# A change to a kernel

A Trainium2 kernel in Tile for eight cores. Each change is traced through the code before it is run; then its result is given, and at the end why.

## The inputs

From the reference program:

~~~python
D_MODEL = 2048
BATCH = 1
SEQ = 512
DEPTH = 1
CHUNK = 64
D_MIX = D_MODEL
SB_WIDTH = D_MIX // 2
LRU_WIDTH = D_MIX - SB_WIDTH
SB_HEAD_DIM = 128
SB_HEADS = SB_WIDTH // SB_HEAD_DIM
LRU_BLOCKS = 8
LRU_BLOCK_DIM = LRU_WIDTH // LRU_BLOCKS
CONV_WIDTH = 4
LRU_C = 8.0
Q_BLOCK = 128
EPS = 1e-6
D_IN = 4 * SB_WIDTH + 2 * LRU_WIDTH
kernel_name = "hybrid_stickbreaking_rglru_block"
_drawn_inputs = setup_float32
def setup_float32(seed: int = 0) -> dict:
    key = jax.random.key(0)
    ks = jax.random.split(key, 14)
    L = DEPTH
    x = jax.random.normal(ks[0], (BATCH, SEQ, D_MODEL), jnp.float32)
    norm_gain = 1.0 + 0.02 * jax.random.normal(ks[1], (L, D_MODEL), jnp.float32)
    w_in = jax.random.normal(ks[2], (L, D_MODEL, D_IN), jnp.float32) * D_MODEL ** -0.5
    q_norm_gain = 1.0 + 0.02 * jax.random.normal(ks[3], (L, SB_HEAD_DIM), jnp.float32)
    k_norm_gain = 1.0 + 0.02 * jax.random.normal(ks[4], (L, SB_HEAD_DIM), jnp.float32)
    conv_w = jax.random.normal(ks[5], (L, CONV_WIDTH, LRU_WIDTH), jnp.float32) * CONV_WIDTH ** -0.5
    conv_b = 0.01 * jax.random.normal(ks[6], (L, LRU_WIDTH), jnp.float32)
    lru_w_a = jax.random.normal(ks[7], (L, LRU_BLOCKS, LRU_BLOCK_DIM, LRU_BLOCK_DIM), jnp.float32) * LRU_BLOCK_DIM ** -0.5
    lru_b_a = 0.01 * jax.random.normal(ks[8], (L, LRU_WIDTH), jnp.float32)
    lru_w_x = jax.random.normal(ks[9], (L, LRU_BLOCKS, LRU_BLOCK_DIM, LRU_BLOCK_DIM), jnp.float32) * LRU_BLOCK_DIM ** -0.5
    lru_b_x = 0.01 * jax.random.normal(ks[10], (L, LRU_WIDTH), jnp.float32)
    u = jax.random.uniform(ks[11], (L, LRU_WIDTH), jnp.float32, minval=0.9, maxval=0.999)
    s = u ** (1.0 / LRU_C)
    lru_lambda = jnp.log(s) - jnp.log1p(-s)
    w_out = jax.random.normal(ks[12], (L, D_MIX, D_MODEL), jnp.float32) * D_MIX ** -0.5
    return {"x": x, "norm_gain": norm_gain, "w_in": w_in, "q_norm_gain": q_norm_gain,
            "k_norm_gain": k_norm_gain, "conv_w": conv_w, "conv_b": conv_b,
            "lru_w_a": lru_w_a, "lru_b_a": lru_b_a, "lru_w_x": lru_w_x, "lru_b_x": lru_b_x,
            "lru_lambda": lru_lambda, "w_out": w_out}
def setup_float32(seed=0):
    import zlib
    import numpy as np
    out = dict(_drawn_inputs(seed))
    spreads = {}
    factors = {'norm_gain': 5.178,
     'q_norm_gain': 8.0,
     'k_norm_gain': 8.0,
     'conv_b': 8.869,
     'lru_b_a': 64.0,
     'lru_b_x': 64.0}
    for name, (base, spread) in spreads.items():
        noise = np.random.default_rng([zlib.crc32(name.encode()), seed]).standard_normal(out[name].shape)
        drawn = base * np.exp(spread * noise) if base else spread * noise
        out[name] = __import__('jax').numpy.asarray(drawn.astype(out[name].dtype))
    for name, factor in factors.items():
        out[name] = (out[name] * factor).astype(out[name].dtype)
    return out
def setup_inputs():
    return {k: jnp.asarray(v).astype(jnp.bfloat16) for k, v in setup_float32(0).items()}
~~~

## The kernel

This version passes the check below.

~~~python
from concourse import bass, mybir
from concourse.kernels.custom_comms.operand import DstId, remote_transfer
from concourse.libnrt import PhysicalAddress, get_dma_mask_from_physical, logical_to_physical_core_id
BF = mybir.dt.bfloat16
F32 = mybir.dt.float32
ACT = mybir.ActivationFunctionType
ALU = mybir.AluOpType
AX = mybir.AxisListType
SH = ("core_a", "core_b", "hbm")
EPS = 1e-6
NEG = -1.0e30
GROUPS = ((0, 1), (3,), (2,))
SET_EXP_LN = "natural_log_exp_and_others"
SET_TANH = "exp_and_others"
def input_shard_spec():
    return {
        "x": (None, None, SH),
        "norm_gain": (None, SH),
        "w_out": (None, None, SH),
        "conv_w": (None, None, SH),
        "conv_b": (None, SH),
        "lru_w_a": (None, SH, None, None),
        "lru_b_a": (None, SH),
        "lru_w_x": (None, SH, None, None),
        "lru_b_x": (None, SH),
        "lru_lambda": (None, SH),
    }
def to_rank0(arm):
    first = arm.logical - arm.logical % 8
    phys = [logical_to_physical_core_id(first + r, arm.node_id_4, trn_type="TRN2") for r in range(8)]
    assert phys[arm.logical % 8] == arm.pa.phys % 128
    masks = [get_dma_mask_from_physical(p, phys[0]) for p in phys]
    pa = PhysicalAddress.from_phys(phys[0])
    return arm.logical % 8, DstId(rid=pa.rid, pnc=pa.pnc), masks[arm.logical % 8], *(sum(m.bit_count() for m in ms) for ms in (masks[1:4], masks[4:]))
def kernel(tc, ins, outs):
    nc = tc.nc
    with (
        tc.sbuf_pool(name="sb", bufs=1) as sb,
        tc.sbuf_pool(name="wk", bufs=2) as wk,
        tc.psum_pool(name="pd", bufs=4) as pd,
        tc.psum_pool(name="ps", bufs=2) as ps,
    ):
        xT = sb.tile([128, 2, 2, 8, 256], BF, name="xT")
        ssqb = sb.tile([128, 8, 4], F32, name="ssqb")
        al = sb.tile([128, 8, 512], BF, name="al")
        asb = [sb.tile([128, 8, 128 * len(t)], BF, name=f"asb{i}") for i, t in enumerate(GROUPS)]
        og = [sb.tile([128, 8, 256], BF, name=f"og{n}") for n in range(4)]
        shared = [xT[:], ssqb[:], al[:]] + [t[:] for t in asb] + [t[:] for t in og]
        with tc.collective(replica_groups=[list(range(8))], shared_outs=shared, sems=18) as cc:
            with tc.manual_schedule():
                body(tc, nc, ins, outs[0], cc, sb, wk, pd, ps, xT, ssqb, al, asb, og)
def body(tc, nc, ins, out, cc, sb, wk, pd, ps, xT, ssqb, al, asb, og):
    x, w_in, w_out = ins["x"], ins["w_in"], ins["w_out"]
    PAT = "R p f -> S p R f"
    nc.scalar.preload_act_table_set(SET_EXP_LN)
    xs = sb.tile([128, 4, 256], BF, name="xs")
    for h in range(2):
        nc.scalar.dma_start(out=xs[:, 2 * h:2 * h + 2, :], in_=x[0, h * 256:(h + 1) * 256, :].rearrange("(n p) f -> p n f", p=128))
    pid = nc.sync.partition_id()
    wv = w_in[0].rearrange("(r c p) (j h f) -> p c r j h f", p=128, c=2, j=6, f=128)
    wt = {(j, c): sb.tile([128, 8, 128], BF, name=f"w{j}_{c}") for j in (4, 5, 1, 0, 3, 2) for c in range(2)}
    def load_w(j, c, lo=0, hi=8):
        nc.sync.dma_start(out=wt[j, c][:, lo:hi, :], in_=wv[:, c, lo:hi, j, bass.ds(pid, 1), :].rearrange("p r h f -> p r (h f)"))
    load_w(4, 0)
    vecg = sb.tile([2, 128], BF, name="vecg")
    nc.scalar.dma_start(out=vecg[:], in_=ins["norm_gain"][0].rearrange("(k p) -> k p", p=128))
    vec = sb.tile([10, 128], BF, name="vec")
    nc.scalar.dma_start(out=vec[0:4, :], in_=ins["conv_w"][0])
    load_w(5, 0)
    ones = sb.tile([128, 128], BF, name="ones")
    nc.vector.memset(ones[:], 1.0)
    nones = sb.tile([128, 128], BF, name="nones")
    nc.vector.memset(nones[:], -1.0)
    ident = sb.tile([128, 128], BF, name="ident")
    nc.gpsimd.affine_select(out=ident[:], in_=ones[:], compare_op=ALU.is_equal, fill=0.0, base=0, pattern=[[-1, 128]], channel_multiplier=1)
    for i, nm in enumerate(("conv_b", "lru_b_a", "lru_b_x", "lru_lambda", "q_norm_gain", "k_norm_gain")):
        nc.gpsimd.dma_start(out=vec[4 + i:5 + i, :], in_=ins[nm][:, :])
    cst = sb.tile([128, 2], F32, name="cst")
    nc.vector.memset(cst[:, 0:1], EPS)
    nc.vector.memset(cst[:, 1:2], 2.0 ** -62)
    epsc, tiny = cst[:, 0:1], cst[:, 1:2]
    msk = sb.tile([128, 128], BF, name="msk")
    nc.vector.memset(msk[:], 0.0)
    xl = sb.tile([128, 515], F32, name="xl")
    nc.vector.memset(xl[:, 0:3], 0.0)
    identf = sb.tile([128, 128], F32, name="identf")
    nc.vector.tensor_copy(identf[:], ident[:])
    warm = ps.tile([128, 512], F32, name="warm", tag="pj")
    for _ in range(14):
        nc.tensor.matmul(warm[:, 0:128], lhsT=ones[:], rhs=ones[:], start=True, stop=True)
    ptx = [ps.tile([128, 2, 256], BF, name=f"ptx{h}", tag="ms") for h in range(2)]
    pvg = ps.tile([128, 1024], BF, name="pvg", tag="pj")
    def tx(h):
        for c in range(2):
            for m in range(2):
                nc.tensor.transpose(ptx[h][:, c, m * 128:(m + 1) * 128], xs[:, 2 * h + m, c * 128:(c + 1) * 128], ident[:])
    tx(0)
    nc.tensor.transpose(pvg[:, 0:2], vecg[:], ident[0:2, 0:2])
    tx(1)
    vg = sb.tile([128, 2], F32, name="vg")
    nc.vector.tensor_copy(vg[:], pvg[:, 0:2])
    mine = sb.tile([128, 2, 2, 256], BF, name="mine")
    ssq = sb.tile([128, 4], F32, name="ssq")
    junk = sb.tile([128, 256], F32, name="junk")
    for n in range(4):
        nc.scalar.activation(junk[:], xs[:, n, :], ACT.Square, accum_out=ssq[:, n:n + 1])
    for c in range(2):
        for h in range(2):
            nc.vector.tensor_scalar(out=mine[:, c, h, :], in0=ptx[h][:, c, :], scalar1=vg[:, c:c + 1], scalar2=None, op0=ALU.mult)
            if (c, h) == (0, 0):
                nc.vector.memset(wt[4, 1][:, 0, 0:1], 0.0)
                load_w(4, 1)
            i = 2 * c + h
            cc.remote_dma_broadcast_einops(xT[:, c, h], mine[:, c, h, :], remote_sem=cc.sems[i], repeat=PAT)
            cc.wait_inc(cc.sems[i], 16, acquire=[xT[:, c, h]])
        if c == 0:
            cc.remote_dma_broadcast_einops(ssqb[:], ssq[:], remote_sem=cc.sems[4], repeat=PAT)
            cc.wait_inc(cc.sems[4], 16, acquire=[ssqb[:]])
    tri = sb.tile([128, 128], BF, name="tri")
    nc.gpsimd.affine_select(out=tri[:], in_=nones[:], compare_op=ALU.is_gt, fill=0.0, base=0, pattern=[[-1, 128]], channel_multiplier=1)
    nc.gpsimd.affine_select(out=msk[:], in_=msk[:], compare_op=ALU.is_gt, fill=NEG, base=0, pattern=[[1, 128]], channel_multiplier=-1)
    e13 = sb.tile([128, 128], BF, name="e13")
    nc.gpsimd.memset(e13[:], 2.0 ** -13)
    for _ in range(34):
        nc.tensor.matmul(warm[:, 0:128], lhsT=ones[:], rhs=ones[:], start=True, stop=True)
    pxl = [pd.tile([128, 256], F32, name=f"pxl{h}", tag="pd") for h in range(2)]
    pgl = [pd.tile([128, 256], F32, name=f"pgl{h}", tag="pd") for h in range(2)]
    def half(p, j, c, h, rng=range(8)):
        for r in rng:
            nc.tensor.matmul(p[h][:], lhsT=wt[j, c][:, r, :], rhs=xT[:, c, h, r, :], start=(c == 0 and r == 0), stop=(c == 1 and r == 7))
    ms = sb.tile([128, 4], F32, name="ms")
    nc.vector.tensor_reduce(out=ms[:], in_=ssqb[:].rearrange("p r n -> p n r"), axis=AX.X, op=ALU.add)
    nc.vector.memset(wt[5, 1][:, 0, 0:1], 0.0)
    load_w(5, 1, 0, 4)
    load_w(5, 1, 4, 8)
    wa = sb.tile([128, 128], BF, name="wa")
    wx = sb.tile([128, 128], BF, name="wx")
    for j in (1, 0, 3, 2):
        for c in range(2):
            load_w(j, c)
            if (j, c) == (1, 0):
                nc.sync.dma_start(out=wa[:], in_=ins["lru_w_a"][0, 0])
                nc.sync.dma_start(out=wx[:], in_=ins["lru_w_x"][0, 0])
    wo = sb.tile([128, 16, 256], BF, name="wo")
    for lo, hi in ((8, 12), (12, 16), (0, 3), (3, 6), (6, 8)):
        nc.sync.dma_start(out=wo[:, lo:hi, :], in_=w_out[0, 128 * lo:128 * hi, :].rearrange("(k p) f -> p k f", p=128))
    lnm = sb.tile([128, 4], F32, name="lnm")
    nc.scalar.activation(lnm[:], ms[:], ACT.Ln, scale=1.0 / 2048, bias=epsc)
    rs = sb.tile([128, 4], F32, name="rs")
    nc.scalar.activation(rs[:], lnm[:], ACT.Exp, scale=-0.5)
    me = sb.tile([128, 4], F32, name="me")
    nc.vector.tensor_scalar(out=me[:], in0=ms[:], scalar1=1.0 / 2048, scalar2=EPS, op0=ALU.mult, op1=ALU.add)
    drm = sb.tile([128, 4, 128], BF, name="drm")
    drh = sb.tile([128, 4, 128], BF, name="drh")
    drl = sb.tile([128, 4, 128], BF, name="drl")
    for n in range(4):
        nc.vector.tensor_scalar(out=drh[:, n, :], in0=identf[:], scalar1=rs[:, n:n + 1], scalar2=None, op0=ALU.mult)
    for n in range(4):
        nc.vector.scalar_tensor_tensor(out=drl[:, n, :], in0=identf[:], scalar=rs[:, n:n + 1], in1=drh[:, n, :], op0=ALU.mult, op1=ALU.subtract)
    half(pxl, 4, 0, 0)
    half(pgl, 5, 0, 0)
    half(pxl, 4, 0, 1)
    half(pgl, 5, 0, 1)
    pR = ps.tile([128, 512], F32, name="pR", tag="ms")
    for i, d in enumerate((drh, drl)):
        nc.tensor.matmul(pR[:], lhsT=ones[:], rhs=d[:].rearrange("p n f -> p (n f)"), start=(i == 0), stop=(i == 1))
    half(pxl, 4, 1, 0)
    R = sb.tile([128, 512], F32, name="R")
    nc.vector.tensor_copy(R[:], pR[:])
    pvec = ps.tile([128, 1024], BF, name="pvec", tag="ms")
    nc.tensor.transpose(pvec[:, 0:10], vec[:], ident[0:10, 0:10])
    vt = sb.tile([128, 10], F32, name="vt")
    nc.vector.tensor_copy(vt[:], pvec[:, 0:10])
    cw, cb, ba, bx, lam, gq, gk = (vt[:, 0:4], vt[:, 4:5], vt[:, 5:6], vt[:, 6:7], vt[:, 7:8], vt[:, 8:9], vt[:, 9:10])
    half(pxl, 4, 1, 1)
    sc = sb.tile([128, 12], F32, name="sc")
    xc = sb.tile([128, 512], F32, name="xc")
    xcb = sb.tile([128, 512], BF, name="xcb")
    def xl_evac(h):
        nc.vector.tensor_tensor(out=xl[:, 3 + h * 256:259 + h * 256], in0=pxl[h][:], in1=R[:, h * 256:(h + 1) * 256], op=ALU.mult)
    def tap(h, i):
        c = slice(h * 256, h * 256 + 256)
        src = xl[:, h * 256 + i:h * 256 + i + 256]
        if i == 0:
            nc.scalar.activation(xc[:, c], src, ACT.Identity, scale=cw[:, 0:1], bias=cb)
        else:
            nc.vector.scalar_tensor_tensor(out=(xcb if i == 3 else xc)[:, c], in0=src, scalar=cw[:, i:i + 1], in1=xc[:, c], op0=ALU.mult, op1=ALU.add)
    xl_evac(0)
    nc.scalar.activation(sc[:, 0:1], lam, ACT.Abs)
    nc.scalar.activation(sc[:, 1:2], sc[:, 0:1], ACT.Exp, scale=-1.0)
    tap(0, 0)
    nc.scalar.activation(sc[:, 2:3], sc[:, 1:2], ACT.Ln, bias=1.0)
    nc.vector.tensor_scalar(out=sc[:, 8:9], in0=ba, scalar1=0.5, scalar2=None, op0=ALU.mult)
    nc.vector.tensor_scalar(out=sc[:, 9:10], in0=bx, scalar1=0.5, scalar2=None, op0=ALU.mult)
    nc.vector.tensor_scalar(out=sc[:, 3:4], in0=lam, scalar1=-1.0, scalar2=0.0, op0=ALU.mult, op1=ALU.max)
    nc.vector.tensor_scalar(out=sc[:, 10:11], in0=gq, scalar1=128 ** -0.5, scalar2=None, op0=ALU.mult)
    tap(0, 1)
    xl_evac(1)
    tap(1, 0)
    nc.scalar.preload_act_table_set(SET_TANH)
    tap(0, 2)
    tap(0, 3)
    for i in range(1, 4):
        tap(1, i)
    for rs_ in (range(0, 4), range(4, 8)):
        half(pgl, 5, 1, 0, rs_)
        half(pgl, 5, 1, 1, rs_)
    nc.vector.tensor_add(sc[:, 4:5], sc[:, 3:4], sc[:, 2:3])
    for n in range(3):
        nc.vector.tensor_scalar(out=sc[:, 5 + n:6 + n], in0=sc[:, 4:5], scalar1=(-4.0, -8.0, 4.0)[n], scalar2=None, op0=ALU.mult)
    gl = sb.tile([128, 512], F32, name="gl")
    for h in range(2):
        nc.vector.tensor_tensor(out=gl[:, h * 256:(h + 1) * 256], in0=pgl[h][:], in1=R[:, h * 256:(h + 1) * 256], op=ALU.mult)
    for n in range(4):
        nc.vector.tensor_scalar(out=drm[:, n, :], in0=identf[:], scalar1=me[:, n:n + 1], scalar2=None, op0=ALU.mult)
    c2, c2x2, nc2, hba, hbx, gqs = (sc[:, i:i + 1] for i in range(5, 11))
    def proj(p, j, ks):
        for k in ks:
            c, r = k // 8, k % 8
            nc.tensor.matmul(p[:], lhsT=wt[j, c][:, r, :], rhs=xT[:, c, :, r, :], start=(k == 0), stop=(k == 15))
    pk = pd.tile([128, 512], F32, name="pk", tag="pd")
    proj(pk, 1, range(0, 5))
    pr = ps.tile([128, 512], F32, name="pr", tag="ms")
    nc.tensor.matmul(pr[:], lhsT=wa[:], rhs=xcb[:], start=True, stop=True)
    pi = ps.tile([128, 512], F32, name="pi", tag="ms")
    nc.tensor.matmul(pi[:], lhsT=wx[:], rhs=xcb[:], start=True, stop=True)
    proj(pk, 1, range(5, 16))
    def f512(name):
        return sb.tile([128, 512], F32, name=name)
    Tr = f512("Tr")
    nc.scalar.activation(Tr[:], pr[:], ACT.Tanh, scale=0.5, bias=hba)
    th = f512("th")
    nc.scalar.activation(th[:], Tr[:], ACT.Tanh, scale=nc2, bias=nc2)
    a2 = f512("a2")
    nc.scalar.activation(a2[:], Tr[:], ACT.Exp, scale=c2x2, bias=c2x2)
    Ti = f512("Ti")
    nc.scalar.activation(Ti[:], pi[:], ACT.Tanh, scale=0.5, bias=hbx)
    Tg = f512("Tg")
    nc.scalar.activation(Tg[:], gl[:], ACT.Tanh, scale=0.5)
    av = f512("av")
    nc.scalar.activation(av[:], Tr[:], ACT.Exp, scale=c2, bias=c2)
    om = f512("om")
    nc.vector.scalar_tensor_tensor(out=om[:], in0=a2[:], scalar=1.0, in1=th[:], op0=ALU.add, op1=ALU.mult)
    ix = f512("ix")
    nc.vector.scalar_tensor_tensor(out=ix[:], in0=Ti[:], scalar=1.0, in1=xcb[:], op0=ALU.add, op1=ALU.mult)
    sg = f512("sgl")
    nc.vector.scalar_tensor_tensor(out=sg[:], in0=Tg[:], scalar=1.0, in1=gl[:], op0=ALU.add, op1=ALU.mult)
    SQ = (2.0 ** -13 / (128 * EPS)) ** 0.5
    s2 = {j: sb.tile([128, 512], BF, name=f"s2_{j}") for j in (0, 1)}
    fk = f512("fk")
    lnq, fq, qk = f512("lnq"), f512("fq"), {j: sb.tile([128, 512], BF, name=f"qk_{j}") for j in (0, 1)}
    def squares(p, j, h):
        c = slice(h * 256, h * 256 + 256)
        nc.scalar.activation(s2[j][:, c], p[:, c], ACT.Square, scale=SQ)
    def sums(j, h, pS):
        c = slice(h * 256, h * 256 + 256)
        nc.tensor.matmul(pS[:], lhsT=e13[:], rhs=drm[:, 2 * h:2 * h + 2, :].rearrange("p n f -> p (n f)"), start=True, stop=False)
        nc.tensor.matmul(pS[:], lhsT=ones[:], rhs=s2[j][:, c], start=False, stop=True)
    def norm_ln(h, pS):
        nc.scalar.activation(lnq[:, h * 256:h * 256 + 256], pS[:], ACT.Ln, scale=1.0 / (128 * SQ * SQ))
    def norm_exp(h, f):
        c = slice(h * 256, h * 256 + 256)
        nc.scalar.activation(f[:, c], lnq[:, c], ACT.Exp, scale=-0.5)
    def norm_mul(p, j, h, gain, f):
        c = slice(h * 256, h * 256 + 256)
        nc.vector.scalar_tensor_tensor(out=qk[j][:, c], in0=p[:, c], scalar=gain, in1=f[:, c], op0=ALU.mult, op1=ALU.mult)
    nc.scalar.activation(s2[1][:], pk[:], ACT.Square, scale=SQ)
    nc.scalar.preload_act_table_set(SET_EXP_LN)
    kn, qn = qk[1], qk[0]
    pq = ps.tile([128, 512], F32, name="pq", tag="pj")
    proj(pq, 0, range(0, 8))
    pSk = [ps.tile([128, 256], F32, name=f"pSk{h}", tag="ms") for h in range(2)]
    sums(1, 0, pSk[0])
    sums(1, 1, pSk[1])
    proj(pq, 0, range(8, 16))
    lo = f512("lo")
    nc.scalar.activation(lo[:], om[:], ACT.Ln, scale=0.25, bias=tiny)
    sq = f512("sq")
    nc.scalar.activation(sq[:], lo[:], ACT.Exp, scale=0.5)
    for h in range(2):
        norm_ln(h, pSk[h])
    norm_exp(0, fk)
    squares(pq, 0, 0)
    squares(pq, 0, 1)
    norm_exp(1, fk)
    u = f512("u")
    nc.vector.tensor_tensor(out=u[:], in0=ix[:], in1=sq[:], op=ALU.mult)
    hs = f512("hs")
    nc.vector.tensor_tensor_scan(out=hs[:], data0=av[:], data1=u[:], initial=0.0, op0=ALU.mult, op1=ALU.add)
    norm_mul(pk, 1, 0, gk, fk)
    g, gc, ge, gL, gx, sgs = (f512(f"g_{i}") for i in range(6))
    pg = ps.tile([128, 512], F32, name="pg", tag="pj")
    pSq = [ps.tile([128, 256], F32, name=f"pSq{h}", tag="ms") for h in range(2)]
    width = [sum(t + 1 for t in ts) * 128 for ts in GROUPS]
    blocks = [[(t, b, 128 * (sum(u + 1 for u in ts if u < t) + b)) for t in ts for b in range(t + 1)] for ts in GROUPS]
    pz = [pd.tile([128, w], F32, name=f"pz{i}", tag="pd") for i, w in enumerate(width)]
    def zmm(i):
        for t, b, at in blocks[i]:
            o = pz[i][:, at:at + 128]
            nc.tensor.matmul(o, lhsT=kn[:, b * 128:(b + 1) * 128], rhs=qn[:, t * 128:(t + 1) * 128], start=True, stop=(b != t))
            if b == t:
                nc.tensor.matmul(o, lhsT=ident[:], rhs=msk[:], start=False, stop=True)
    def fw(name, dt=F32):
        return [sb.tile([128, w], dt, name=f"{name}{i}") for i, w in enumerate(width)]
    za, ze, zL, sp, ls, tt, wgt = fw("za"), fw("ze"), fw("zL"), fw("sp", BF), fw("ls"), fw("tt"), fw("wgt", BF)
    ys = [sb.tile([128, 128 * len(ts)], BF, name=f"ys{i}") for i, ts in enumerate(GROUPS)]
    v = sb.tile([128, 4, 128], BF, name="v")
    pa = {}
    def s_za(i):
        nc.scalar.activation(za[i][:], pz[i][:], ACT.Abs)
    def s_ze(i):
        nc.scalar.activation(ze[i][:], za[i][:], ACT.Exp, scale=-1.0)
    def s_zL(i):
        nc.scalar.activation(zL[i][:], ze[i][:], ACT.Ln, bias=1.0)
    def s_sp(i):
        nc.vector.scalar_tensor_tensor(out=sp[i][:], in0=pz[i][:], scalar=0.0, in1=zL[i][:], op0=ALU.max, op1=ALU.add)
    def s_ls(i):
        nc.vector.scalar_tensor_tensor(out=ls[i][:], in0=pz[i][:], scalar=0.0, in1=zL[i][:], op0=ALU.min, op1=ALU.subtract)
    def s_pa(i):
        pa[i] = ps.tile([128, 512], F32, name="pa", tag="ms")
        for t, b, at in blocks[i]:
            for j in range(b, t + 1):
                c = at + 128 * (j - b)
                nc.tensor.matmul(pa[i][:, at:at + 128], lhsT=(tri if j == b else nones)[:], rhs=sp[i][:, c:c + 128], start=(j == b), stop=(j == t))
    def s_tt(i):
        nc.vector.tensor_tensor(out=tt[i][:], in0=pa[i][:, 0:width[i]], in1=ls[i][:], op=ALU.add)
    def s_w(i):
        nc.scalar.activation(wgt[i][:], tt[i][:], ACT.Exp)
    def s_po(i):
        for t, b, at in blocks[i]:
            nc.tensor.matmul(po[:, t * 128:(t + 1) * 128], lhsT=v[:, b, :], rhs=wgt[i][:, at:at + 128], start=(b == 0), stop=(b == t))
    def s_ys(i):
        c = slice(GROUPS[i][0] * 128, (GROUPS[i][-1] + 1) * 128)
        nc.vector.tensor_tensor(out=ys[i][:], in0=po[:, c], in1=sgs[:, c], op=ALU.mult)
        cc.remote_dma_broadcast_einops(asb[i][:], ys[i][:], remote_sem=cc.sems[6 + i], repeat=PAT, local_sem=cc.sems[9])
        cc.wait_inc(cc.sems[6 + i], 16, acquire=[asb[i][:]])
    pv = {}
    def vproj(n):
        h, m = n // 2, n % 2
        if not m:
            pv[h] = ps.tile([128, 2, 128], F32, name="pv", tag="pj")
        for k in range(16):
            c, r = k % 2, k // 2
            nc.tensor.matmul(pv[h][:, m, :], lhsT=xT[:, c, h, r, m * 128:(m + 1) * 128], rhs=wt[2, c][:, r, :], start=(k == 0), stop=(k == 15))
    def vevac(h):
        nc.vector.tensor_tensor(out=v[:, 2 * h:2 * h + 2, :], in0=pv[h][:], in1=rs[:, 2 * h:2 * h + 2].unsqueeze(2).to_broadcast([128, 2, 128]), op=ALU.mult)
    def vevac_act(n):
        nc.scalar.activation(v[:, n, :], pv[n // 2][:, n % 2, :], ACT.Copy, scale=rs[:, n:n + 1])
    pO = {}
    def oL(n, lo=0, hi=256):
        pO[n, lo] = pd.tile([128, hi - lo], F32, name="pO", tag="pd")
        for r in range(8):
            nc.tensor.matmul(pO[n, lo][:], lhsT=al[:, r, n * 128:(n + 1) * 128], rhs=wo[:, 8 + r, lo:hi], start=(r == 0), stop=False)
    def oS(n, lo=0, hi=256):
        i = [n in ts for ts in GROUPS].index(True)
        at = 128 * (n - GROUPS[i][0])
        for r in range(8):
            nc.tensor.matmul(pO[n, lo][:], lhsT=asb[i][:, r, at:at + 128], rhs=wo[:, r, lo:hi], start=False, stop=(r == 7))
        nc.vector.tensor_tensor(out=og[n][:, 0, lo:hi], in0=pO[n, lo][:], in1=xs[:, n, lo:hi], op=ALU.add)
    def finish(order):
        for arm in tc.SwitchCoreId([mybir.EngineType.Pool, mybir.EngineType.SP], n=256):
            rank, dst, mask, near, far = to_rank0(arm)
            for n in order:
                cols = ((0, 128), (128, 256)) if n == order[-1] else ((0, 256),)
                if rank:
                    sem = cc.sems[(10 if rank < 4 else 14) + n]
                    for lo, hi in cols:
                        cc.remote_dma_fused([remote_transfer(dst_ids=[dst], dma_engine_mask=mask, remote_sem=sem.sem, src=og[n][:, 0, lo:hi], dst=og[n][:, rank, lo:hi])], local_sem=cc.sems[9])
                else:
                    for first, inc, lo in ((10, near, 0), (14, far, 4)):
                        cc.wait_inc(cc.sems[first + n], inc * len(cols), acquire=[og[n][:, max(lo, 1):lo + 4, :]])
                        nc.sync.dma_start(out=out[0, n * 128:(n + 1) * 128, lo * 256:(lo + 4) * 256], in_=og[n][:, lo:lo + 4, :].rearrange("p r f -> p (r f)"))
            sent = (5 * mask.bit_count() if rank else 0) + len(GROUPS) * nc.gpsimd.remote_dma_broadcast_local_sem_inc
            cc.wait_inc(cc.sems[9], sent, acquire_for_writing=[t[:] for t in ys] + [og[n][:, 0, :] for n in range(4)], block_collective=True)
    def g1():
        nc.vector.tensor_tensor(out=g[:], in0=pg[:], in1=R[:], op=ALU.mult)
    def g2():
        nc.vector.tensor_scalar(out=gc[:], in0=g[:], scalar1=-80.0, scalar2=None, op0=ALU.max)
    def g3():
        nc.scalar.activation(ge[:], gc[:], ACT.Exp, scale=-1.0)
    def g4():
        nc.scalar.activation(gL[:], ge[:], ACT.Ln, bias=1.0)
    def g6():
        nc.scalar.activation(gx[:], gL[:], ACT.Exp, scale=-1.0)
    def g7():
        nc.vector.tensor_tensor(out=sgs[:], in0=gx[:], in1=g[:], op=ALU.mult)
    proj(pg, 3, range(0, 2))
    sums(0, 0, pSq[0])
    sums(0, 1, pSq[1])
    proj(pg, 3, range(2, 8))
    for h in range(2):
        norm_ln(h, pSq[h])
    for h in range(2):
        norm_exp(h, fq)
    norm_mul(pq, 0, 0, gqs, fq)
    zmm(0)
    norm_mul(pk, 1, 1, gk, fk)
    norm_mul(pq, 0, 1, gqs, fq)
    yl = sb.tile([128, 512], BF, name="yl")
    nc.vector.scalar_tensor_tensor(out=yl[:], in0=hs[:], scalar=0.5, in1=sg[:], op0=ALU.mult, op1=ALU.mult)
    cc.remote_dma_broadcast_einops(al[:], yl[:], remote_sem=cc.sems[5], repeat=PAT)
    cc.wait_inc(cc.sems[5], 16, acquire=[al[:]])
    s_za(0)
    s_ze(0)
    s_zL(0)
    proj(pg, 3, range(8, 10))
    zmm(1)
    zmm(2)
    proj(pg, 3, range(10, 14))
    s_za(1)
    s_za(2)
    s_ze(1)
    s_sp(0)
    s_ls(0)
    s_pa(0)
    s_tt(0)
    proj(pg, 3, range(14, 16))
    s_ze(2)
    s_w(0)
    s_zL(1)
    s_zL(2)
    g1()
    g2()
    s_sp(1)
    s_sp(2)
    s_ls(1)
    g3()
    vproj(0)
    vproj(1)
    vevac_act(0)
    g4()
    vevac_act(1)
    g6()
    s_pa(1)
    s_pa(2)
    s_tt(1)
    s_ls(2)
    g7()
    s_w(1)
    vproj(2)
    po = ps.tile([128, 512], F32, name="po", tag="pj")
    s_po(0)
    s_ys(0)
    s_tt(2)
    s_w(2)
    vproj(3)
    vevac(1)
    oL(0)
    s_po(1)
    s_ys(1)
    oL(1)
    s_po(2)
    s_ys(2)
    oS(0)
    oS(1)
    oL(3)
    oS(3)
    oL(2, 0, 128)
    oS(2, 0, 128)
    oL(2, 128, 256)
    oS(2, 128, 256)
    finish((0, 1, 3, 2))
~~~

## The check

Each version is built for the chip and then run in the instruction-level simulator with its race detector on. The run must end, and the outputs must be finite and agree with the reference within bounds. A version can fail by a data race, a semaphore race, a deadlock, NaN or inf, wrong values, a read of memory that it has not written, or a refusal by the build. The simulator fills memory that was never written with NaN and refuses most reads of bytes that still belong to an earlier tile. Tile gives a tile its slot at its first write; tiles of one tag take their slots in the order in which the code first writes them, while other ready work may be reordered; a deadlock over slots is found when the kernel is built.

## Change 1, to the kernel above

~~~diff
--- before.py
+++ after.py
@@ -84,7 +84,6 @@
     xl = sb.tile([128, 515], F32, name="xl")
     nc.vector.memset(xl[:, 0:3], 0.0)
     identf = sb.tile([128, 128], F32, name="identf")
-    nc.vector.tensor_copy(identf[:], ident[:])
     warm = ps.tile([128, 512], F32, name="warm", tag="pj")
     for _ in range(14):
         nc.tensor.matmul(warm[:, 0:128], lhsT=ones[:], rhs=ones[:], start=True, stop=True)
@@ -114,13 +113,12 @@
             cc.remote_dma_broadcast_einops(xT[:, c, h], mine[:, c, h, :], remote_sem=cc.sems[i], repeat=PAT)
             cc.wait_inc(cc.sems[i], 16, acquire=[xT[:, c, h]])
         if c == 0:
+            nc.vector.tensor_copy(identf[:], ident[:])
             cc.remote_dma_broadcast_einops(ssqb[:], ssq[:], remote_sem=cc.sems[4], repeat=PAT)
             cc.wait_inc(cc.sems[4], 16, acquire=[ssqb[:]])
     tri = sb.tile([128, 128], BF, name="tri")
     nc.gpsimd.affine_select(out=tri[:], in_=nones[:], compare_op=ALU.is_gt, fill=0.0, base=0, pattern=[[-1, 128]], channel_multiplier=1)
     nc.gpsimd.affine_select(out=msk[:], in_=msk[:], compare_op=ALU.is_gt, fill=NEG, base=0, pattern=[[1, 128]], channel_multiplier=-1)
-    e13 = sb.tile([128, 128], BF, name="e13")
-    nc.gpsimd.memset(e13[:], 2.0 ** -13)
     for _ in range(34):
         nc.tensor.matmul(warm[:, 0:128], lhsT=ones[:], rhs=ones[:], start=True, stop=True)
     pxl = [pd.tile([128, 256], F32, name=f"pxl{h}", tag="pd") for h in range(2)]
@@ -148,9 +146,6 @@
     nc.scalar.activation(lnm[:], ms[:], ACT.Ln, scale=1.0 / 2048, bias=epsc)
     rs = sb.tile([128, 4], F32, name="rs")
     nc.scalar.activation(rs[:], lnm[:], ACT.Exp, scale=-0.5)
-    me = sb.tile([128, 4], F32, name="me")
-    nc.vector.tensor_scalar(out=me[:], in0=ms[:], scalar1=1.0 / 2048, scalar2=EPS, op0=ALU.mult, op1=ALU.add)
-    drm = sb.tile([128, 4, 128], BF, name="drm")
     drh = sb.tile([128, 4, 128], BF, name="drh")
     drl = sb.tile([128, 4, 128], BF, name="drl")
     for n in range(4):
@@ -211,8 +206,8 @@
     gl = sb.tile([128, 512], F32, name="gl")
     for h in range(2):
         nc.vector.tensor_tensor(out=gl[:, h * 256:(h + 1) * 256], in0=pgl[h][:], in1=R[:, h * 256:(h + 1) * 256], op=ALU.mult)
-    for n in range(4):
-        nc.vector.tensor_scalar(out=drm[:, n, :], in0=identf[:], scalar1=me[:, n:n + 1], scalar2=None, op0=ALU.mult)
+    er = sb.tile([128, 512], BF, name="er")
+    nc.gpsimd.tensor_scalar(out=er[:], in0=R[:], scalar1=-2.0, scalar2=2.0 ** -20, op0=ALU.pow, op1=ALU.mult)
     c2, c2x2, nc2, hba, hbx, gqs = (sc[:, i:i + 1] for i in range(5, 11))
     def proj(p, j, ks):
         for k in ks:
@@ -252,10 +247,10 @@
     def squares(p, j, h):
         c = slice(h * 256, h * 256 + 256)
         nc.scalar.activation(s2[j][:, c], p[:, c], ACT.Square, scale=SQ)
+        nc.vector.tensor_tensor(out=s2[j][:, c], in0=s2[j][:, c], in1=er[:, c], op=ALU.add)
     def sums(j, h, pS):
         c = slice(h * 256, h * 256 + 256)
-        nc.tensor.matmul(pS[:], lhsT=e13[:], rhs=drm[:, 2 * h:2 * h + 2, :].rearrange("p n f -> p (n f)"), start=True, stop=False)
-        nc.tensor.matmul(pS[:], lhsT=ones[:], rhs=s2[j][:, c], start=False, stop=True)
+        nc.tensor.matmul(pS[:], lhsT=ones[:], rhs=s2[j][:, c], start=True, stop=True)
     def norm_ln(h, pS):
         nc.scalar.activation(lnq[:, h * 256:h * 256 + 256], pS[:], ACT.Ln, scale=1.0 / (128 * SQ * SQ))
     def norm_exp(h, f):
@@ -265,6 +260,7 @@
         c = slice(h * 256, h * 256 + 256)
         nc.vector.scalar_tensor_tensor(out=qk[j][:, c], in0=p[:, c], scalar=gain, in1=f[:, c], op0=ALU.mult, op1=ALU.mult)
     nc.scalar.activation(s2[1][:], pk[:], ACT.Square, scale=SQ)
+    nc.vector.tensor_tensor(out=s2[1][:], in0=s2[1][:], in1=er[:], op=ALU.add)
     nc.scalar.preload_act_table_set(SET_EXP_LN)
     kn, qn = qk[1], qk[0]
     pq = ps.tile([128, 512], F32, name="pq", tag="pj")
@@ -280,13 +276,11 @@
     for h in range(2):
         norm_ln(h, pSk[h])
     norm_exp(0, fk)
+    u = f512("u")
+    nc.vector.tensor_tensor(out=u[:], in0=ix[:], in1=sq[:], op=ALU.mult)
     squares(pq, 0, 0)
     squares(pq, 0, 1)
     norm_exp(1, fk)
-    u = f512("u")
-    nc.vector.tensor_tensor(out=u[:], in0=ix[:], in1=sq[:], op=ALU.mult)
-    hs = f512("hs")
-    nc.vector.tensor_tensor_scan(out=hs[:], data0=av[:], data1=u[:], initial=0.0, op0=ALU.mult, op1=ALU.add)
     norm_mul(pk, 1, 0, gk, fk)
     g, gc, ge, gL, gx, sgs = (f512(f"g_{i}") for i in range(6))
     pg = ps.tile([128, 512], F32, name="pg", tag="pj")
@@ -384,10 +378,10 @@
         nc.scalar.activation(gx[:], gL[:], ACT.Exp, scale=-1.0)
     def g7():
         nc.vector.tensor_tensor(out=sgs[:], in0=gx[:], in1=g[:], op=ALU.mult)
-    proj(pg, 3, range(0, 2))
+    proj(pg, 3, range(0, 4))
     sums(0, 0, pSq[0])
     sums(0, 1, pSq[1])
-    proj(pg, 3, range(2, 8))
+    proj(pg, 3, range(4, 9))
     for h in range(2):
         norm_ln(h, pSq[h])
     for h in range(2):
@@ -396,6 +390,8 @@
     zmm(0)
     norm_mul(pk, 1, 1, gk, fk)
     norm_mul(pq, 0, 1, gqs, fq)
+    hs = f512("hs")
+    nc.vector.tensor_tensor_scan(out=hs[:], data0=av[:], data1=u[:], initial=0.0, op0=ALU.mult, op1=ALU.add)
     yl = sb.tile([128, 512], BF, name="yl")
     nc.vector.scalar_tensor_tensor(out=yl[:], in0=hs[:], scalar=0.5, in1=sg[:], op0=ALU.mult, op1=ALU.mult)
     cc.remote_dma_broadcast_einops(al[:], yl[:], remote_sem=cc.sems[5], repeat=PAT)
@@ -403,10 +399,10 @@
     s_za(0)
     s_ze(0)
     s_zL(0)
-    proj(pg, 3, range(8, 10))
+    proj(pg, 3, range(9, 11))
     zmm(1)
     zmm(2)
-    proj(pg, 3, range(10, 14))
+    proj(pg, 3, range(11, 16))
     s_za(1)
     s_za(2)
     s_ze(1)
@@ -414,7 +410,6 @@
     s_ls(0)
     s_pa(0)
     s_tt(0)
-    proj(pg, 3, range(14, 16))
     s_ze(2)
     s_w(0)
     s_zL(1)
~~~

### Trace

1. The diff in order:
- The `identf` copy (Vector) moves from before `warm` into `if c == 0:`, ahead of the `ssqb` broadcast.
- `e13` and its Pool memset go.
- `me` and `drm` are no longer allocated, and the Vector line that fills `me` goes.
- The four Vector ops that fill `drm` are replaced by `er`, [128,512] BF, written on Pool from `R` with pow and mult.
- `squares` gains a Vector in-place add of `er` to a half of `s2[j]`.
- `sums` drops from two matmuls to one (tag "ms").
- The whole `s2[1]` gets the same Vector add.
- `u` moves ahead of `squares(pq, ...)`. The scan into `hs` moves to just before `yl`.
- `proj(pg, 3, ...)` is cut at different points (tag "pj").

2. `identf`. Is it read before its new write? Its readers are `drh` and `drl` (`in0=identf[:]`), which come after `rs`, well below the broadcasts, and the `drm` reader is gone. The source `ident` is written by Pool's `affine_select`. Vector reaches the copy after the `mine` multiplies for c=0, and these need `ptx`, whose transposes already need `ident`. The copy therefore adds no new dependency, and the write precedes every read.

3. Removed names. `e13`, `me` and `drm` had one user chain, ending in `sums`. The printed `sums` now names only `ones` and `s2`. `ms` keeps its reader `lnm`. No name is left dangling, and no wait was attached to these lines.

4. Is `er` legal? `nc.gpsimd.tensor_scalar(out=er[:], in0=R[:], scalar1=-2.0, ..., op0=ALU.pow, op1=ALU.mult)` reads `R`, an SBUF F32 tile, and writes SBUF BF. The Trainium skill's PSUM page bars GpSimd from PSUM; neither operand is there. Shapes are 512 against 512. The skill does not list which engine takes pow, so an engine refusal remains a small unknown. `R` is written by `nc.vector.tensor_copy(R[:], pR[:])` long before, and Tile tracks that edge between engines.

5. Can the Pool queue stall at `er` and hold something it needs? Any Pool work ahead of it is the constant selects, small loads, the `xT` and `ssqb` broadcasts and possibly their waits. None depends on `er`. The `al` broadcast is written after it and needs `yl`. `R` needs `rs`, which needs `ssqb`, already broadcast above. No cycle starts here.

6. Value. `R` holds rs = (ms/2048 + EPS)^-0.5 for the token, the same on every partition. `R` to the -2 is the old `me`; times 2^-20 is `er`. Summing over 128 partitions through `ones` gives 128·2^-20 = 2^-13 times `me`. The old term was one diagonal entry per column times 2^-13, also 2^-13·`me`. The exact sums match.

7. Does the BF rounding of `s2 + er` lose the term? SQ² = 2^-13/(128e-6) = 0.954. With gain near 5.178 and weights scaled by D_MODEL^-0.5, p is about 5 and a typical `s2` about 25. BF spacing there is about 0.125, while `er` is about 1e-6, so the add usually returns `s2` unchanged. The lost part is about 1.2e-4 against a row sum near 128·25 = 3200, below 1e-7 relative. The matmul sums 128 squares, so Ln sees a clearly positive number. R is positive, so pow is finite. The suspicion is true as a rounding fact but has no visible weight.

8. `s2` ordering. For j=1: ACT writes `s2[1][:]` by Square, Vector reads it and rewrites it, and PE reads it in `sums(1, 0)` and `sums(1, 1)`. For j=0, each `squares(pq, 0, h)` does ACT Square on columns 0:256 or 256:512, then the Vector add on that slice, before `sums(0, h)`. All bytes of `er[:, c]` are written once, in full, before. Is the in-place add a hazard? Source and destination are the same addresses exactly, element by element, with no offset overlap. Tile sets the ACT→Vector→PE semaphores.

9. `sums` flags. `start=True, stop=True` on one matmul of [128,256] F32, 1 KiB in its own bank, overwrites the whole tile. The skill's PSUM page says the first matmul of a group clears the has-written bits; here the group is that single matmul. First writers of pSk0, pSk1, pSq0, pSq1 keep their order in "ms" after pr and pi, which `Tr` and `Ti` free.

10. Cycle check around k. Vector: `om`, `ix`, `sg`, add to `s2[1]`, `u`, two adds to `s2[0]`, `norm_mul(pk, 1, 0)`. ACT: Square `s2[1]`, `lo`, `sq`, `norm_ln` twice, `norm_exp(0)`, Squares of pq, `norm_exp(1)`. PE: `proj(pq)` 0..7, `sums(1,0)`, `sums(1,1)`, `proj(pq)` 8..15. `lo` needs `om`, earlier on Vector. `u` needs `sq`, which needs only `lo`. `norm_ln` needs PE, which needs the Vector add placed before `u`. The `s2[0]` adds need ACT Squares, which need `proj(pq)` and `norm_exp(0)`, neither of which needs a later Vector op. No edge points backwards.

11. `hs`. The scan now sits after `norm_mul(pq, 0, 1)`. It reads `av` and `u`, both written above; `yl` reads `hs` right after. `ix`, `av` and `u` are bufs=1 tiles with their own names, so nothing reuses them. Written before read holds.

12. `proj(pg)`: ranges 0–3, 4–8, 9–10, 11–15 cover k=0..15 once. The start falls at k=0 and the stop at k=15. `sums(0, ...)` between pieces targets another bank, so pg's open group keeps its bits. `pg` takes the slot of `warm`, and `g1` reads it after k=15. The last piece now precedes `s_pa(0)` on PE and needs only `wt[3, c]` and `xT`. The pv and po slots still follow pq, pg and pv[0], whose readers are unmoved: `norm_mul(pq, 0, 1)`, `g1`, `vevac_act`. No slot wait turns back.

13. Weighing. Dependencies, banks and names all close. The riskiest new access is the Pool read of `R` into `er`, closed by the earlier `nc.vector.tensor_copy(R[:], pR[:])` and SBUF placement. What remains open is acceptance of pow on that engine, which no printed line denies. The forecast is that the version passes.

Verdict before the run: it passes the check (chance of passing: 88 in 100).

### Result

The version was refused by the build.

~~~text
AssertionError: tensor_scalar on nc.gpsimd: op0=pow and op1=mult must each be one of bypass, add, subtract, mult, max, min, is_equal, is_gt, is_ge, is_le, is_lt, the Pool engine's TENSOR_SCALAR op set (neuron-cc: NCC_IXCG966 "Instruction engine check failed (Pool)"; a bit-vector op pair is a Vector-engine-only form there, NCC_IBIR766). not_equal and the bit-vector ops run on nc.vector.tensor_scalar; divide, pow, mod and abs_max on neither engine's tensor_scalar
~~~

## Trying a fix

The build refuses the new `nc.gpsimd.tensor_scalar` that writes `er` because of `op0=ALU.pow`; its `op1=ALU.mult` is in the Pool set that the message prints. Step 4 left pow open and step 13 let it pass. Vector's tensor_scalar refuses pow too, and divide, so changing only the engine or the operation cannot help. No other printed line uses either operation. The repair must supply 2^-20 · R^-2 from accepted operations. A Vector reciprocal of `R` yields R^-1 in F32; Pool can square it with a mult and scale it by 2^-20 with another. Mending it at `er` keeps the single matmul in `sums`, both in-place adds and the rest of the reordering.

~~~diff
--- before.py
+++ after.py
@@ -208,5 +208,8 @@
         nc.vector.tensor_tensor(out=gl[:, h * 256:(h + 1) * 256], in0=pgl[h][:], in1=R[:, h * 256:(h + 1) * 256], op=ALU.mult)
     er = sb.tile([128, 512], BF, name="er")
-    nc.gpsimd.tensor_scalar(out=er[:], in0=R[:], scalar1=-2.0, scalar2=2.0 ** -20, op0=ALU.pow, op1=ALU.mult)
+    ri = sb.tile([128, 512], F32, name="ri")
+    nc.vector.reciprocal(ri[:], R[:])
+    nc.gpsimd.tensor_tensor(out=ri[:], in0=ri[:], in1=ri[:], op=ALU.mult)
+    nc.gpsimd.tensor_scalar(out=er[:], in0=ri[:], scalar1=2.0 ** -20, scalar2=None, op0=ALU.mult)
     c2, c2x2, nc2, hba, hbx, gqs = (sc[:, i:i + 1] for i in range(5, 11))
     def proj(p, j, ks):
~~~

Every operation left on Pool is mult, and the reciprocal runs on Vector over a positive SBUF tile. `ri` adds 2 KiB per partition, while `e13`, `drm` and `me` are gone, so space should suffice. Vector needs only `R` for the reciprocal, and Pool needs only `ri`, so no cycle arises. The product keeps the value of `er`. The remaining risk is a second fault hidden by the early refusal, chiefly in the moved Vector work. Chance of passing: 88 in 100.

The patched version passed the check.

The run confirms that the patched version builds and agrees with the reference in the simulator; it was not run on a chip. The patch cures the fault. It gives up the single-instruction form of `er`: one Vector and two Pool operations and 2 KiB of `ri` replace it. The forecast's "Every operation left on Pool is mult" holds only for the patched lines, since the selects use `ALU.is_equal` and `ALU.is_gt`.

## Why change 1 failed

A Pool `tensor_scalar` must take each of its operations from that engine's TENSOR_SCALAR set, and the build checks this before any simulation. The rule comes from the message. Before the change `drm` was filled by Vector `tensor_scalar` lines with mult alone, and Pool had no `tensor_scalar` at all. Shapes, dtypes, SBUF placement and the order of the writes play no part.

On a chip. The build refuses this version, so no program exists and nothing reaches a chip.

The trace in hindsight. Step 4 went wrong. It quoted the deciding line and asked whether it was legal, but tested only memory, shape and the order after `R`. It called the engine's acceptance of pow "a small unknown", and step 13 let the pass rest on "no printed line denies". Absence of a rule closed the step.

The printed code gave a hint without settling the matter. Every other `tensor_scalar` uses mult, add or max on `nc.vector`. Every inverse square root is built as `ACT.Ln` followed by `ACT.Exp` with `scale=-0.5`, as in `lnm` and `rs`, and no other line uses `ALU.pow`. The new line was the kernel's first pow and its first Pool arithmetic on a tile, so its operation needed its own check against Pool's op set.

These numbers hold on recount: SQ² about 0.954, 128 · 2^-20 = 2^-13, a BF spacing of 0.125 near 25, and k covered once by 0–3, 4–8, 9–10 and 11–15. The value argument in steps 6 and 7 fits the patched version, which keeps the same adds of `er` and agreed with the reference.

To carry over. When a change puts a `tensor_scalar` on Pool, check `op0` and `op1` each against that engine's op set, not only memory and shape. By the message, pow and divide are refused there on Pool and on Vector alike.
